# A change to a kernel

A Trainium2 kernel in Tile. Each change is traced through the code before it is run; then its result is given, and at the end why.

## The inputs

From the reference program:

~~~python
D_MODEL = 1024
BATCH = 1
SEQ = 128
DEPTH = 2
DEC_BATCH = 1
DEC_SEQ = 512
PAST_LEN = 128
GRID_W = 64
EPS = 1e-6
H_Q = 8
H_KV = 2
HEAD_DIM = 128
ATTN_W = H_Q * HEAD_DIM
KV_W = H_KV * HEAD_DIM
ROPE_THETA = 10000.0
Q_BLOCK = 128
D_INNER = 2 * D_MODEL
SSM_HEAD_DIM = 64
SSM_HEADS = D_INNER // SSM_HEAD_DIM
SSM_GROUPS = 4
SSM_STATE = 128
SSM_CONV = 3
SSM_CHUNK = 128
CONV_CH = D_INNER + 2 * SSM_GROUPS * SSM_STATE
D_FF = 2816
FFN_CONV = 3
IN_SIZES = (ATTN_W, KV_W, KV_W, D_INNER, CONV_CH, 2 * SSM_HEADS, D_MODEL, D_MODEL)
IN_W = ATTN_W + 2 * KV_W + D_INNER + CONV_CH + 2 * SSM_HEADS + 2 * D_MODEL
kernel_name = 'hybrid_dit_gqa_ssd_convffn_step'
_drawn_inputs = setup_inputs
def setup_inputs(seed: int = 0) -> dict:
    key = jax.random.key(seed)
    ks = jax.random.split(key, 26)
    f32 = jnp.float32
    def nrm(k, shape, s):
        return jax.random.normal(k, shape, f32) * s
    dt0 = jnp.exp(jax.random.uniform(ks[14], (DEPTH, 2, SSM_HEADS), f32, math.log(1e-3), math.log(1e-1)))
    return {
        'x_prompt': nrm(ks[0], (BATCH, SEQ, D_MODEL), 1.0),
        'x_sample': nrm(ks[1], (DEC_BATCH, DEC_SEQ, D_MODEL), 1.0),
        'c': nrm(ks[2], (DEC_BATCH, D_MODEL), 1.0),
        'cache_k': nrm(ks[3], (DEC_BATCH, DEPTH, PAST_LEN, H_KV, HEAD_DIM), 1.0),
        'cache_v': nrm(ks[4], (DEC_BATCH, DEPTH, PAST_LEN, H_KV, HEAD_DIM), 1.0),
        'state_ssd': nrm(ks[5], (DEC_BATCH, DEPTH, 2, SSM_HEADS, SSM_HEAD_DIM, SSM_STATE), 0.5),
        'c_ctx': nrm(ks[6], (D_MODEL,), 1.0),
        'w_mod': nrm(ks[7], (DEPTH, D_MODEL, 6 * D_MODEL), D_MODEL ** -0.5),
        'b_mod': nrm(ks[8], (DEPTH, 6 * D_MODEL), 0.01),
        'w_in': nrm(ks[9], (DEPTH, D_MODEL, IN_W), D_MODEL ** -0.5),
        'q_norm': 1.0 + nrm(ks[10], (DEPTH, HEAD_DIM), 0.02),
        'k_norm': 1.0 + nrm(ks[11], (DEPTH, HEAD_DIM), 0.02),
        'conv_w': nrm(ks[12], (DEPTH, SSM_CONV, CONV_CH), SSM_CONV ** -0.5),
        'conv_b': nrm(ks[13], (DEPTH, CONV_CH), 0.01),
        'dt_bias': dt0 + jnp.log(-jnp.expm1(-dt0)),
        'a_log': jnp.log(jax.random.uniform(ks[15], (DEPTH, 2, SSM_HEADS), f32, 1.0, 16.0)),
        'd_skip': 1.0 + nrm(ks[16], (DEPTH, SSM_HEADS), 0.02),
        'ssd_norm': 1.0 + nrm(ks[17], (DEPTH, D_INNER), 0.02),
        'w_attn_o': nrm(ks[18], (DEPTH, ATTN_W, D_MODEL), ATTN_W ** -0.5),
        'w_ssd_o': nrm(ks[19], (DEPTH, D_INNER, D_MODEL), D_INNER ** -0.5),
        'w_out': nrm(ks[20], (DEPTH, D_MODEL, D_MODEL), D_MODEL ** -0.5),
        'w_up': nrm(ks[21], (DEPTH, D_MODEL, 2 * D_FF), D_MODEL ** -0.5),
        'ffn_conv_w': nrm(ks[22], (DEPTH, FFN_CONV, 2 * D_FF), FFN_CONV ** -0.5),
        'ffn_conv_b': nrm(ks[23], (DEPTH, 2 * D_FF), 0.01),
        'w_down': nrm(ks[24], (DEPTH, D_FF, D_MODEL), D_FF ** -0.5),
    }
def setup_inputs(seed=0):
    import zlib
    import numpy as np
    out = dict(_drawn_inputs(seed))
    spreads = {}
    factors = {'cache_k': 4.022,
     'cache_v': 3.617,
     'q_norm': 8.0,
     'k_norm': 2.805,
     'conv_b': 4.295,
     'd_skip': 8.0,
     'ssd_norm': 5.975,
     'ffn_conv_b': 6.792}
    for name, (base, spread) in spreads.items():
        noise = np.random.default_rng([zlib.crc32(name.encode()), seed]).standard_normal(out[name].shape)
        drawn = base * np.exp(spread * noise) if base else spread * noise
        out[name] = __import__('jax').numpy.asarray(drawn.astype(out[name].dtype))
    for name, factor in factors.items():
        out[name] = (out[name] * factor).astype(out[name].dtype)
    return out
~~~

## The kernel

This version passes the check below. Parts that the changes do not touch are left out, as marked.

~~~python
import numpy as np
import concourse.bass as bass
import concourse.tile as tile
from concourse import mybir
from concourse._compat import with_exitstack
F32 = mybir.dt.float32
F32R = mybir.dt.float32r
BF16 = mybir.dt.bfloat16
U8 = mybir.dt.uint8
AF = mybir.ActivationFunctionType
ALU = mybir.AluOpType
AX = mybir.AxisListType
PSUM = bass.MemoryType.PSUM
DRAM = bass.MemoryType.DRAM
DEPTH = 2
P = 128
NT = 5
TOK = 640
# ... lines 19 to 30 stand in the diff
SCALE = 128.0 ** -0.5
NFF = 22
C_Q, C_K, C_Z, C_X, C_B, C_C, C_DT, C_GA, C_GS = 0, 1024, 1536, 3584, 5632, 6144, 6656, 6720, 7744
def col(c):
    return 0 if c == 0 else 130 + (c - 1) * P
def _mask(dims, cache={}):
    m = cache.get(dims)
# ... lines 38 to 51 left out
class _Tile:
    def __init__(self, tag, bufs):
        self.tag, self.bufs = tag, bufs
# ... lines 55 to 65 left out
class Flow:
# ... lines 67 to 81 left out
    def tile(self, pool, shape, dt, tag, name, bufs=1, dram=False):
        t = pool.tile(list(shape), dt, tag=tag, name=name, bufs=bufs)
        rec = _Tile(None if dram else tag, bufs)
        self.tiles[t.tensor.name] = rec
        return t
    def _region(self, ap):
# ... lines 88 to 91 left out
        if t.tag is None:
            return t, 0, 1, ap.offset, ap.offset + sum(s * (n - 1) for s, n in dims) + 1
        ps, pn = dims[0]
        p0, f0 = divmod(ap.offset, ps)
        m = _mask(tuple(dims[1:])) << f0
        if ap.space == PSUM:
            m = sum(1 << b for b in range(ps // 512) if m >> (512 * b) & ((1 << 512) - 1))
# ... lines 99 to 113 left out
    def record(self, lane, fn, call, args, kw):
# ... lines 115 to 132 left out
        for a in outs:
# ... lines 134 to 138 left out
            for lst in (t.writes, t.reads):
                keep = []
# ... lines 141 to 196 left out
    def issue(self):
# ... lines 198 to 218 left out
        def offer(i):
            lane, _, _, _, touched, _ = ops[i]
# ... lines 221 to 238 left out
        while done < n:
# ... lines 240 to 253 left out
            while coming[e] and coming[e][0][0] <= tb:
                _, i = heapq.heappop(coming[e])
                heapq.heappush(avail[e], (self.RANK[e][ops[i][5]], i))
            _, i = heapq.heappop(avail[e])
            _, _, cost, _, touched, _ = ops[i]
# ... lines 259 to 274 left out
            else:
                if e == "pe":
                    while tb >= (tick + 1) * self.TICK:
# ... lines 278 to 309 left out
def hybrid_step_kernel(
    ctx, tc, x_prompt, x_sample, cond_lat, cache_k, cache_v, state_ssd, cond_ctx, w_mod, b_mod, w_in,
    q_norm, k_norm, conv_w, conv_b, dt_bias, a_log, d_skip, ssd_norm, w_attn_o, w_ssd_o, w_out, w_up,
    ffn_conv_w, ffn_conv_b, w_down, consts, y_p, y_s, new_k, new_v, new_s,
):
    nc = tc.nc
    flow = Flow(nc)
    act, dve, pe, pool, dma = flow.act, flow.dve, flow.pe, flow.pool, flow.dma
    kp = ctx.enter_context(tc.tile_pool(name="kp", bufs=1))
    wp = ctx.enter_context(tc.tile_pool(name="wp", bufs=3))
    slabs = ctx.enter_context(tc.tile_pool(name="slabs", bufs=1))
    tmp = ctx.enter_context(tc.tile_pool(name="tmp", bufs=1))
    smp = ctx.enter_context(tc.tile_pool(name="smp", bufs=4))
    pf = ctx.enter_context(tc.tile_pool(name="pf", bufs=3, space=PSUM))
    pp = ctx.enter_context(tc.tile_pool(name="pp", bufs=1, space=PSUM))
    p1 = ctx.enter_context(tc.tile_pool(name="p1", bufs=2, space=PSUM))
    pq = ctx.enter_context(tc.tile_pool(name="pq", bufs=1, space=PSUM))
    dr = ctx.enter_context(tc.tile_pool(name="dr", bufs=1, space=DRAM))
    uid = [0]
# ... lines 329 to 336 stand in the diff
        c = "f" if flow.cls == "f" else "d"
        return flow.tile(tmp, shape, dt, "tmp" + c, nm("tmp"), NTMP[c])
    def t2(shape=(P, 512), dt=F32):
        return cv(shape, dt)
    def sm(n, tag=None, bufs=4, dt=F32):
        tag = tag or f"sm{n}{flow.cls}"
        return flow.tile(smp, [P, n], dt, tag, nm("sm"), bufs)
    def keep(shape, dt, tag):
        return flow.tile(kp, shape, dt, tag, nm(tag), 1)
    def ps2():
        return flow.tile(pp, [P, 2, 512], F32, "pp", nm("pp"), 1)
    def ps1():
        if flow.cls == "f":
            return flow.tile(pq, [P, 512], F32, "pq", nm("pq"), 1)
        return flow.tile(p1, [P, 512], F32, "p1", nm("p1"), 2)
    def psf():
        return flow.tile(pf, [P, 512], F32, "pf", nm("pf"), 3)
    def scratch(name, shape, dt=F32):
        return flow.tile(dr, shape, dt, name, name, 1, dram=True)
    def mm(out, lhsT, rhs, start, stop):
        pe.matmul(out, lhsT=lhsT, rhs=rhs, start=start, stop=stop)
    def bc(ap, shape):
        return ap.to_broadcast(list(shape))
    cst = keep([P, 3 * P], F32, "cst")
    ident, trif, trib = cst[:, 0:P], cst[:, P:2 * P], cst[:, 2 * P:3 * P]
    mask = keep([P, P], U8, "mask")
    ones = keep([P, P], F32, "ones")
    dve.memset(ones, 1.0)
    neghalf = keep([P, 8], F32, "neghalf")
    dve.memset(neghalf, -0.5)
    pick = keep([P, 2, 2], F32R, "pick")
    def emit_consts():
# ... lines 369 to 373 left out
        for k in range(2):
            act.copy(pick[:, k, k:k + 1], ones[:, 0:1])
    cT = keep([P, 2, 8], F32, "cT")
    def emit_cond():
# ... lines 378 to 385 left out
        act.activation(ctan, pc[:, 0:16], AF.Tanh, scale=0.5)
        dve.tensor_scalar(craw, pc[:, 0:16], 0.5, None, ALU.mult)
        dve.scalar_tensor_tensor(cT.rearrange("p a b -> p (a b)"), ctan, 1.0, craw, ALU.add, ALU.mult)
    modrow, attn_s, x_s, bm_s, row_s, sz_s, tg_s, ga_s, pb_s, y_sc = [], [], [], [], [], [], [], [], [], []
    for l in range(DEPTH):
        modrow.append(scratch(f"modrow{l}", [2, 6144]))
        attn_s.append(scratch(f"attn{l}", [2, NT, P, 512]))
        x_s.append(scratch(f"xs{l}", [4, NT, P, 512]))
        bm_s.append(scratch(f"bm{l}", [4, P, 3, PADW]))
        row_s.append(scratch(f"row{l}", [4, NT, 2, 8, P]))
        sz_s.append(scratch(f"sz{l}", [4, NT, P, 512]))
        tg_s.append(scratch(f"tg{l}", [4, NT, P, 512]))
        ga_s.append(scratch(f"ga{l}", [2, NT, P, 512]))
        pb_s.append(scratch(f"pb{l}", [2, NT, P, 512]))
        y_sc.append(scratch(f"y{l}", [4, NT, P, 512]))
    xres = scratch("xres", [NT, 2, P, 512])
    def wraw(parts, wide):
        r = slabd([P, 2048]) if wide else flow.tile(wp, [P, 2048], F32, "wr", nm("wr"), 2)
        o = 0
        for ap in parts:
            a, b = ap.shape[1], ap.shape[2]
# ... lines 407 to 409 left out
    def wprep(parts, wide=False):
        if callable(parts):
            return parts()
        parts, scales = parts if isinstance(parts, tuple) else (parts, None)
        r, n = wraw(parts, wide) if wide != 2 else (None, 2048)
        hi = flow.tile(wp, [P, 2048], F32R, "wh", nm("wh"), 3)
        lo = flow.tile(wp, [P, 2048], F32R, "wl", nm("wl"), 3)
        if wide == 2:
            for j in range(4):
                o = slice(j * 512, j * 512 + 512)
# ... lines 420 to 423 left out
                act.copy(hi[:, o], t)
                dve.tensor_sub(lo[:, o], t, hi[:, o].bitcast(F32))
        elif scales is None:
            act.copy(hi[:, 0:n], r[:, 0:n])
            dve.tensor_sub(lo[:, 0:n], r[:, 0:n], hi[:, 0:n].bitcast(F32))
        else:
            for j, w in enumerate(scales()):
                o = slice(j * 512, j * 512 + 512)
                act.mul(hi[:, o], r[:, o], w)
                dve.scalar_tensor_tensor(lo[:, o], r[:, o], w, hi[:, o].bitcast(F32), ALU.mult, ALU.subtract)
        return hi, lo
    def w_feat(w, l, c0, n=256, k0=0, kn=8):
        return [w[l, k0 * P:(k0 + kn) * P, c0:c0 + n].rearrange("(k p) f -> p k f", p=P)]
    def w_tok(w, l, c0, k0, kn=4):
        return [w[l, k0 * P:(k0 + kn) * P, c0:c0 + 512].rearrange("(k p) f -> p k f", p=P)]
    def split(hi, lo, src):
        act.copy(hi, src)
        dve.tensor_sub(lo, src, hi.bitcast(F32))
    def tok_major(units, xT, ks):
        ps = psf()
        n = len(ks)
        for a, kt in enumerate(ks):
            uh, ul = units[a // 4]
            wh = uh[:, (a % 4) * 512:(a % 4) * 512 + 512]
            wl = ul[:, (a % 4) * 512:(a % 4) * 512 + 512]
            xh, xl = xT(0, kt), xT(1, kt)
            mm(ps, xh, wh, a == 0, False)
            mm(ps, xl, wh, False, False)
            mm(ps, xh, wl, False, a == n - 1)
# ... lines 453 to 472 stand in the diff
                    split(pieces[4 * i + 2 * r], pieces[4 * i + 2 * r + 1], t)
                tiles.append(lambda a, kt, i=i: pieces[4 * i + 2 * (kt // 4) + a][:, kt % 4, :])
        return tiles, load
    def feat_half(unit, cw, o, xT, n):
        ps = psf()[:, 0:n]
        uh, ul = unit
        for kt in range(8):
            wh = uh[:, kt * cw + o:kt * cw + o + P]
            wl = ul[:, kt * cw + o:kt * cw + o + P]
            xh, xl = xT(0, kt), xT(1, kt)
            mm(ps, wh, xh, kt == 0, False)
            mm(ps, wh, xl, False, False)
# ... lines 485 to 501 stand in the diff
        def raw(self, k):
            j, b = int(k[0]) - 1, int(k[1]) - 1
            return self.R[j][:, :, b * TH:b * TH + TH]
        def part(self, k, src=None):
            x = self.X[k]
            if k == "12":
                for i in range(2):
                    split(x[0][i], x[1][i], self.raw(k)[:, 2 * i:2 * i + 2])
# ... lines 510 to 528 stand in the diff
                return x[a][kt // 2][:, kt % 2, :] if isinstance(x, list) else x[:, a, kt % 4, :]
            return of
    class Sums:
        def __init__(self, parts):
            r, _ = wraw(parts, False)
            v = r.rearrange("p (j k i c) -> p j k i c", j=2, k=4, i=2)
            hl = [[flow.tile(wp, [P, 4, 4, P], F32R, n, nm(n), 3) for n in ("wh", "wl")] for _ in range(2)]
            def put(t, o, n, src):
                h, l = hl[t][0][:, o:o + n], hl[t][1][:, o:o + n]
                src = src if n > 1 else src.unsqueeze(1)
                split(h, l, src)
# ... lines 540 to 556 left out
    def product(ps, w, x, start):
        wh, wl = w
        for k in range(4):
            for j, (w, b) in enumerate(((wh, 0), (wh, 1), (wl, 0))):
# ... lines 561 to 564 left out
    def halves(raw):
        return (slice(0, P), raw[:, 1:P + 1]), (slice(P, TH), raw[:, P + 3:TH + 3])
    behind = []
    def catch_up():
        while behind:
            behind.pop(0)()
    def win_unit(W, X, bufs, taps, done):
        W, X = W.w, X.X
        a, c = psf()[:, 0:TH], psf()[:, 0:TH]
        flow.cls = "d"
        ta, tb = cv((P, 2, TH)), cv((P, 2, TH))
        b = flow.tile(p1, [P, 512], F32, "p1", nm("p1"), 2)[:, 0:TH]
        flow.cls = "f"
# ... lines 578 to 582 left out
        def conv(k, raw, cc):
            w0, w1, w2, bias = taps(k)
            act.activation(cc, raw[:, 1:COLS + 1], AF.Identity, scale=w1, bias=bias)
            conv_taps(raw, cc, w0, w2)
            done(k)
        product(a, W["a11"], X["11"], True)
        now(act.copy, p1c, a)
        product(c, W["s1"], X["t1"], True)
        now(act.copy, p5c, c)
        catch_up()
        product(a, W["s2"], X["t2"], False)
        now(act.copy, u2, a)
        product(b, W["a12"], X["21"], True)
        r0, c0 = bufs(0)
        for src, dst in halves(r0):
            now(dve.tensor_add, dst, p1c[:, src], b[:, src])
        product(c, W["s4"], X["22"], False)
        now(dve.tensor_add, r0[:, TH + 3:COLS + 1], u2, c)
        product(a, W["s3"], X["t3"], False)
        now(act.copy, u3, a)
        conv(0, r0, c0)
        def rest():
            product(a, W["a22"], X["t4"], False)
            r1, c1 = bufs(1)
            dve.scalar_tensor_tensor(r1[:, TH + 3:COLS + 1], u3, -1.0, p5c, ALU.mult, ALU.subtract)
# ... lines 608 to 610 left out
        behind.append(rest)
    def rstd_of(ss, n, scale, eps=EPS):
        pool.tensor_scalar(ss, ss, scale, eps, ALU.mult, ALU.add)
        pool.tensor_tensor(ss, ss, neghalf[:, 0:n], op=ALU.pow)
    def norm_x(xh, xns, junk):
# ... lines 616 to 621 left out
        for n in range(2):
            dve.tensor_scalar(xns[n], xh[n], ss, None, ALU.mult)
    def norm_T(xn, ps=None):
        ps = flow.tile(p1, [P, 512], F32, "p1", nm("p1"), 2) if ps is None else ps
        for k in range(4):
            pe.transpose(ps[:, k * P:(k + 1) * P], xn[:, k * P:(k + 1) * P], ident)
        return ps.rearrange("p (k t) -> p k t", k=4)
    def norm_mod(src, h, i, n, modT, hT, on_act):
        cnd = 1 if i == 0 else 0
        for k in range(4):
            sc = modT[:, cnd, 8 + 4 * n + k:9 + 4 * n + k]
            sh = modT[:, cnd, 4 * n + k:4 * n + k + 1]
            if on_act:
# ... lines 635 to 651 stand in the diff
        dma.dma_start(modrow[l][:, m * 512:(m + 1) * 512], br[0:2, :])
    def mw():
        return t2() if flow.cls == "m" else flow.tile(tmp, [P, 512], F32, "mw", nm("mw"), 1)
    def mod_bias(l, m):
        br = mw()
        dma.dma_start(br[0:2, :], bc(b_mod[l:l + 1, m * 512:(m + 1) * 512], [2, 512]))
        return br
    def mod_gen(l, m):
        acc = [flow.tile(tmp, [P, 512], F32, "macc", nm("macc"), 2) for _ in range(2)]
        for kt in range(8):
            w = mw()
            dma.dma_start(w, w_mod[l, kt * P:(kt + 1) * P, m * 512:(m + 1) * 512])
            for cnd in range(2):
                s = cT[:, cnd, kt:kt + 1]
                if kt == 0:
                    dve.tensor_scalar(acc[cnd], w, s, None, ALU.mult)
                else:
                    dve.scalar_tensor_tensor(acc[cnd], w, s, acc[cnd], ALU.mult, ALU.add)
            yield
        ps = ps1()
        for cnd in range(2):
            hi, lo = t2(dt=F32R), t2(dt=F32R)
            split(hi, lo, acc[cnd])
# ... lines 675 to 679 left out
    def beside(n=1):
        for _ in range(n):
            while side and next(side[0], 0) == 0:
                side.pop(0)
    def mod_T_first(ws):
        t = sm(32, "modT", 2).rearrange("p (a b) -> p a b", a=2)
        cs = sm(32, "modT", 2, F32R).rearrange("p (k r a) -> p k r a", k=8, r=2)
        split(cs[:, :, 0, :], cs[:, :, 1, :], cT.rearrange("p a k -> p k a"))
        for n in range(2):
            for m in range(2):
                us = ws[4 * n + 2 * m:4 * n + 2 * m + 2]
                ps = psf()
                for kt in range(8):
                    for r in range(2):
                        w = us[kt // 4][r][:, (kt % 4) * 512:(kt % 4) * 512 + 512]
                        mm(ps[0:4, :], cs[:, kt].rearrange("p r a -> p (r a)"), w, kt + r == 0, kt + r == 8)
                flow.cls = "d"
                rows = t2() if n else flow.tile(tmp, [P, 512], F32, "macc", nm("macc"), 2)
# ... lines 698 to 700 left out
                act.copy(rows[0:4, :], ps[0:4, :])
                pt = flow.tile(p1, [P, 512], F32, "p1", nm("p1"), 2)
# ... lines 703 to 705 left out
                dve.tensor_reduce(tv, pt[:, 0:24].rearrange("p (k r a) -> p a k r", k=4, r=3), AX.X, ALU.add)
# ... lines 707 to 709 left out
    def mod_T(l, which):
# ... lines 711 to 716 left out
        ps = ps1()
        pe.transpose(ps[:, 0:32], r[0:32, :], ident[0:32, 0:32])
        t = sm(32, "modT", 2).rearrange("p (a b) -> p a b", a=2)
        act.copy(t.rearrange("p a b -> p (a b)"), ps[:, 0:32])
        dve.tensor_scalar(t[:, :, 8:16], t[:, :, 8:16], 1.0, None, ALU.add)
        return t
    def gate_bc(l, which, n):
        res = []
        for cnd in range(2):
            g = t2()
            o = which * 3072 + 2048 + n * 512
            dma.dma_start(g, bc(modrow[l][cnd:cnd + 1, o:o + 512], [P, 512]))
            res.append(g)
        return res
# ... lines 731 to 744 stand in the diff
    def silu2(raw, cc):
        raw = raw[:, 0:COLS]
        act.activation(raw, cc, AF.Tanh)
        dve.scalar_tensor_tensor(cc, raw, 1.0, cc, ALU.add, ALU.mult)
    pending = []
    def later(fn):
        old = list(pending)
# ... lines 752 to 760 left out
    def add(specs, fn):
        items.append((specs, fn))
    def small_tables(l, S):
# ... lines 764 to 767 left out
        ps = ps1()
        pe.transpose(ps[:, 0:112], r[0:112, :], ident[0:112, 0:112])
        S["nw"] = keep([P, 16], F32, "nw")
        act.copy(S["nw"], ps[:, 96:112])
        S["cw"] = keep([P, 4, 24], F32, "cw")
# ... lines 773 to 779 left out
        ps = ps1()
        pe.transpose(ps[:, 0:88], ra[0:88, :], ident[0:88, 0:88])
        pe.transpose(ps[:, 88:176], rb[0:88, :], ident[0:88, 0:88])
        S["fw"] = keep([P, 4, 2, NFF], F32, "fw")
        v = ps[:, 0:176].rearrange("p (i a j) -> p i a j", i=4, a=2)
        act.copy(S["fw"].rearrange("p i a j -> p (i a j)"), ps[:, 0:176])
        S["dtb"] = keep([64, 1], F32, "dtb")
        dma.dma_start(S["dtb"], dt_bias[l].rearrange("d (h o) -> (d h) o", o=1))
        S["ea"] = keep([P, 64], F32, "ea")
        dma.dma_start(S["ea"], bc(a_log[l].rearrange("d h -> (d h)").unsqueeze(0), [P, 64]))
        act.activation(S["ea"], S["ea"], AF.Exp)
        S["dsk"] = keep([P, 32], F32, "dsk")
        dma.dma_start(S["dsk"], bc(d_skip[l:l + 1, :], [P, 32]))
    def rope_tables(l, S):
        rp = slabd([P, 20, P])
        S["rope"] = rp
        qs, kn = rp[:, 16, :], rp[:, 17, :]
        dma.dma_start(qs, bc(q_norm[l:l + 1, :], [P, P]))
        dma.dma_start(kn, bc(k_norm[l:l + 1, :], [P, P]))
        dve.tensor_scalar(qs, qs, SCALE, None, ALU.mult)
# ... lines 800 to 802 left out
        for a, w in ((0, qs), (1, kn)):
            dve.tensor_mul(rp[:, 8 * a:8 * a + 4, :], cs, bc(w.unsqueeze(1), [P, 4, P]))
# ... lines 805 to 811 left out
    Ss = [{} for _ in range(DEPTH)]
    def layer(l):
        S = Ss[l]
# ... lines 815 to 871 left out
                ps = tok_major(ws, tile_h(S["hT"], i), range(8))
# ... lines 873 to 882 left out
        def q_item(g):
            def fn(ws):
# ... lines 885 to 890 left out
                for i in range(NT):
                    ps = tok_major(ws, tile_h(S["hT"], i), range(8))
                    q = qk_normed(ps, 0, 4, i, 0)
                    pt = transpose_to(q, 4)
                    if i == 0:
                        act.copy(qc, pt)
                    else:
                        o = slice((i - 1) * P, i * P)
                        split(qT[0][:, :, o], qT[1][:, :, o], pt)
            return fn
        def attn_out(o, g, i):
            t = t2()
            act.copy(t, o)
            dma.dma_start(attn_s[l][g, i], t)
        def attn_gen(g):
# ... lines 906 to 912 left out
            dve.tensor_reduce(mx, sv, AX.X, ALU.max, negate=True)
            pr = t2((P, 4, P))
            for h in range(4):
                act.activation(pr[:, h, :], sv[:, h, :], AF.Exp, bias=mx[:, h:h + 1], accum_out=sums[:, h:h + 1])
            dve.reciprocal(sums, sums)
            dve.scalar_tensor_tensor(pr, pr, 0.5, bc(sums.unsqueeze(2), [P, 4, P]), ALU.mult, ALU.mult)
            pT = t2()
            act.copy(pT, transpose_to(pr, 4).rearrange("p h d -> p (h d)"))
# ... lines 921 to 924 left out
            for t in range(4):
                q0 = t * P
                pr = []
                for h in range(4):
                    pr.append(cv((P, TOK)))
# ... lines 930 to 938 left out
                    act.activation(
                        pr[h].rearrange("p (a b) -> p a b", a=2), s[:, :, 0:HT], AF.Exp,
                        bias=mx, accum_out=sums,
                    )
                    dve.reciprocal(sums, sums)
                    dve.tensor_scalar(pr[h], pr[h], sums, 0.5, ALU.mult, ALU.mult)
                    beside()
                o = ps1()
                for kt in range(NT):
                    pt = ps1()
                    for h in range(4):
                        pe.transpose(pt[:, h * P:(h + 1) * P], pr[h][:, kt * P:(kt + 1) * P], ident)
                    ph, pl = t2(dt=F32R), t2(dt=F32R)
                    split(ph, pl, pt)
                    vh = V[:, kt, g * P:(g + 1) * P]
                    vl = V[:, 5 + kt, g * P:(g + 1) * P]
                    mm(o, vh, ph, kt == 0, False)
                    mm(o, vh, pl, False, False)
                    mm(o, vl, ph, False, kt == NT - 1)
                    if kt % 2 == 0:
                        beside()
                attn_out(o, g, t + 1)
                yield
        def dt_item(ws):
# ... lines 963 to 971 stand in the diff
                pe.transpose(pt[:, c * 64:(c + 1) * 64], raw[0:64, col(c):col(c) + P], ident[0:64, 0:64])
# ... lines 973 to 982 stand in the diff
            act.copy(x, pt[:, 0:n])
            u = arr()
            act.activation(u, pt[:, 0:n], AF.Abs)
            act.activation(u, u, AF.Exp, scale=-1.0)
            s = arr()
            dve.tensor_scalar(s, u, 2.0, None, ALU.add)
# ... lines 989 to 992 left out
            dve.tensor_scalar(w, u, 1.0 / 19, None, ALU.mult)
            for d in (17, 15, 13, 11, 9, 7, 5, 3):
                dve.scalar_tensor_tensor(w, w, 1.0 / d, u, ALU.add, ALU.mult)
            dve.scalar_tensor_tensor(w, w, 1.0, s, ALU.add, ALU.mult)
            dve.tensor_scalar(w, w, 2.0, None, ALU.mult)
# ... lines 998 to 1003 left out
            dve.scalar_tensor_tensor(da, dt, -1.0, bc(S["ea"].unsqueeze(1), [P, NT, 64]), ALU.mult, ALU.mult)
            pc = ps1()
            pcv = pc[:, 0:n].rearrange("p (c d h) -> p c d h", c=NT, d=2)
            for d, tr in ((0, trif), (1, trib)):
                mm(pc[:, d * 160:(d + 1) * 160], tr, da[:, :, 32 * d:32 * d + 32], True, True)
# ... lines 1009 to 1011 left out
            for d in range(2):
                act.copy(cum[:, :, d, :], pc[:, d * 160:(d + 1) * 160].rearrange("p (c h) -> p c h", c=NT))
# ... lines 1014 to 1023 left out
            for c in range(NT):
                pr = ps1()
                mm(pr[0:64, 0:256], da[:, c, :], cst[:, P:3 * P], True, True)
                act.copy(rb[0:32, c, :], pr[0:32, 0:P])
                act.copy(rb[32:64, c, :], pr[32:64, P:2 * P])
# ... lines 1029 to 1033 left out
        def to_tok(cc, dst):
            for c0, n in ((0, 3), (3, 2)):
                pt = ps1()
                for c in range(n):
                    pe.transpose(pt[:, c * P:(c + 1) * P], cc[:, col(c0 + c):col(c0 + c) + P], ident)
                act.copy(dst[:, c0:c0 + n, :], pt[:, 0:n * P].rearrange("p (c f) -> p c f", c=n))
        def xbc_conv(unit, cw_, o, j):
            w = S["cw"]
            raw, cc = conv_bufs()
            for h in range(2):
                ps = feat_half(unit, cw_, o, part_h(S["hT"], h), HALF[h])
                conv_in(raw, cc, ps, h, w[:, 1, j:j + 1], w[:, 3, j:j + 1])
            conv_taps(raw, cc, w[:, 0, j:j + 1], w[:, 2, j:j + 1])
            silu2(raw, cc)
            return cc
        def x_item(g, u):
            def fn(ws):
                for a in range(2):
                    jj = 2 * u + a
                    cc = xbc_conv(ws[0], 256, a * P, 4 * g + jj)
                    def out(cc=cc, jj=jj):
                        st = cv((P, NT, P))
                        to_tok(cc, st)
# ... lines 1057 to 1059 left out
        def bc_item(g):
            def fn(ws):
                cc = xbc_conv(ws[0], P, 0, 16 + g)
                dma.dma_start(bm_s[l][g, :, 0, 0:COLS], cc)
                def out(cc=cc):
                    st = cv((P, NT, P))
                    to_tok(cc, st)
                    dma.dma_start(bm_s[l][g, :, 2, 0:TOK], st.rearrange("p c f -> p (c f)"))
                later(out)
                cc = xbc_conv((ws[0][0][:, 1024:2048], ws[0][1][:, 1024:2048]), P, 0, 20 + g)
                dma.dma_start(bm_s[l][g, :, 1, 0:COLS], cc)
                flush()
            return fn
        def z_item(g):
            def fn(ws):
                for i in range(NT):
                    ps = tok_major(ws, tile_h(S["hT"], i), range(8))
                    tz = t2()
                    act.activation(tz, ps, AF.Tanh, scale=0.5)
                    dve.scalar_tensor_tensor(tz, tz, 1.0, ps, ALU.add, ALU.mult)
                    dma.dma_start(sz_s[l][g, i], tz)
            return fn
        def gate_item(u):
            def fn(ws):
                for i in range(NT):
                    ps = tok_major(ws, tile_h(S["hT"], i), range(8))
                    tg = t2()
                    act.activation(tg, ps, AF.Tanh, scale=0.5)
# ... lines 1088 to 1093 left out
        def ssd_gen(g):
            hs = slice(8 * g, 8 * g + 8)
            def hd(t, c, d):
                return t[:, c, 32 * d + 8 * g:32 * d + 8 * g + 8]
            if g == 0:
                S["ssq"] = keep([P, NT, 4], F32, "ssq")
            def x_chunk(c):
# ... lines 1101 to 1107 stand in the diff
            Bf, Cf, Bt = raw[:, 0, :], raw[:, 1, :], raw[:, 2, 0:TOK].rearrange("p (c n) -> p c n", c=NT)
            pa, pb = ps1(), ps1()
            for c in range(NT):
                o = col(c)
                dst = pb[:, 0:P] if c == 0 else pa[:, (c - 1) * P:c * P]
                mm(dst, Bf[:, o:o + P], Cf[:, o:o + P], True, True)
            s = slice(0, COLS)
            act.copy(bm[:, 0, s], Cf[:, s])
            dve.tensor_sub(bm[:, 1, s], Cf[:, s], Bf[:, s])
            cb = cv((P, NT, P))
            act.copy(cb[:, 0, :], pb[:, 0:P])
            act.copy(cb[:, 1:5, :], pa.rearrange("p (c f) -> p c f", c=4))
            dg = cv((P, NT, P))
            cbd = sm(5)
            dve.tensor_mul(dg, cb, bc(ident.unsqueeze(1), [P, NT, P]))
            dve.tensor_reduce(cbd, dg, AX.X, ALU.add)
            e2 = sm(40, "e2", 2).rearrange("p (a b) -> p a b", a=NT)
            dve.tensor_mul(e2, S["dt"][:, :, 32 + 8 * g:40 + 8 * g], bc(cbd.unsqueeze(2), [P, NT, 8]))
            dve.tensor_add(e2, e2, bc(S["dsk"][:, hs].unsqueeze(1), [P, NT, 8]))
# ... lines 1127 to 1129 left out
            def xdd(x, c, d):
                t = t2((P, 8, 64))
                dve.tensor_mul(t, heads(x), bc(hd(S["dd"], c, d).unsqueeze(2), [P, 8, 64]))
                return t.rearrange("p h q -> p (h q)")
            x = x_chunk(0)
            for d in range(2):
# ... lines 1136 to 1140 left out
                act.copy(st, ps.rearrange("p (q n) -> p q n", q=4))
                dma.dma_start(new_s[0, l, d, hs].rearrange("(q t) p n -> (t p) q n", t=2), st)
            yield
            hb = slabd([P, 5, 512])
            def init(d, dst):
                t = t2((P, 4, P))
                dma.dma_start(t, state_ssd[0, l, d, hs].rearrange("(q t) p n -> (t p) q n", t=2))
                act.copy(dst, transpose_to(t, 4).rearrange("p h d -> p (h d)"))
            def advance(x, c, d, old, new):
# ... lines 1150 to 1152 left out
                dve.tensor_mul(
                    new.rearrange("p (h q) -> p h q", h=8), old.rearrange("p (h q) -> p h q", h=8),
                    bc(hd(S["et"], c, d).unsqueeze(2), [P, 8, 64]),
                )
                dve.tensor_add(new, new, ps)
# ... lines 1158 to 1163 left out
            def tail(c, y):
                pt = transpose_to(y.rearrange("p (k f) -> p k f", k=4), 4)
                t = t2((P, 4, P))
                act.copy(t, pt)
                dma.dma_start(y_sc[l][g, c], t.rearrange("p k t -> p (k t)"))
            put_off = None
            for c in range(NT):
                x = x_chunk(c)
                R = slabd([P, 2, 8, P])
# ... lines 1173 to 1235 left out
        def ssd_oA_item(n):
            def fn(ws):
                for i in range(NT):
                    ps = tok_major(ws, S["yA"][i], range(8))
                    t = t2()
                    act.copy(t, ps)
# ... lines 1242 to 1247 left out
        def ssd_oB_item(n):
            def fn(ws):
                if n == 0:
                    rs = sm(NT, "rs", 1)
                    S["rs"] = rs
                    dve.tensor_reduce(rs, S["ssq"], AX.X, ALU.add)
                    rstd_of(rs, NT, 1.0 / (4 * 2048))
                    dve.tensor_scalar(rs, rs, 0.25, None, ALU.mult)
                    S["mT"] = [[slabd([P, 4, TOK], F32R) for _ in range(2)] for _ in range(2)]
                mT = S["mT"]
                for i in range(NT):
# ... lines 1259 to 1262 left out
                    ps = tok_major(ws, S["yB"][i], range(8))
                    dve.tensor_add(pb, ps, pb)
                    dve.scalar_tensor_tensor(pb, tg, 1.0, pb, ALU.add, ALU.mult)
                    dve.scalar_tensor_tensor(ga, pb, S["rs"][:, i:i + 1], ga, ALU.mult, ALU.add)
                    def out(ga=ga, i=i):
                        pt = transpose_to(ga.rearrange("p (k t) -> p k t", k=4), 4)
                        o = slice(i * P, (i + 1) * P)
                        split(mT[0][n][:, :, o], mT[1][n][:, :, o], pt)
# ... lines 1271 to 1273 left out
        def x_update(i, n, ps, g, first, out=None):
# ... lines 1275 to 1280 left out
        def w_out_item(n):
            def fn(ws):
# ... lines 1283 to 1285 left out
                if n == 1:
                    S["h2"] = Blocks() if l in WIN else new_hT()
                for i in range(NT):
                    ps = tok_major(ws, tile_of(S["mT"], i * P), range(8))
                    x, t = x_update(i, n, ps, g, l == 0)
                    if n == 1:
                        norm_tile(x_load(i, 0, False), x, t, i, S["modT2"], S["h2"])
                        if l in WIN and i == 2:
                            S["h2"].part("11")
                            S["h2"].part("21")
                if l in WIN and n == 1:
                    S["h2"].part("12")
                    S["h2"].part("22")
# ... lines 1299 to 1316 stand in the diff
                        if h == 0:
                            for src, dst in halves(raw):
                                act.copy(dst, ps[:, src])
                        else:
                            act.copy(raw[:, TH + 3:COLS + 1], ps)
                            act.activation(
                                cc, raw[:, 1:COLS + 1], AF.Identity, scale=f[:, 1, s, j:j + 1], bias=f[:, 3, s, j:j + 1]
                            )
                    else:
                        ps = feat_half(ws[s], 256, a * P, part_h(S["h2"], h), HALF[h])
                        conv_in(raw, cc, ps, h, f[:, 1, s, j:j + 1], f[:, 3, s, j:j + 1])
                    if h == 1:
                        conv_taps(raw, cc, f[:, 0, s, j:j + 1], f[:, 2, s, j:j + 1])
                        gated(a, s)
                def gated(a, s):
                    if s == 1:
                        k = jl + a
# ... lines 1334 to 1342 stand in the diff
                        if isinstance(ws[s], Sums):
                            win_unit(
                                ws[s], S["h2"], lambda a, s=s: new(a, s),
                                lambda a, s=s: [f[:, r, s, j0 + a:j0 + a + 1] for r in range(4)],
                                lambda a, s=s: gated(a, s),
                            )
                        else:
# ... lines 1350 to 1352 left out
                                    catch_up()
                    return
                if p == 0 and jl == 0:
                    seq = [(a, s, h) for h in range(2) for a in range(2) for s in range(2)]
                else:
                    seq = [(a, s, h) for a in range(2) for s in range(2) for h in range(2)]
                for a, s, h in seq:
# ... lines 1360 to 1367 stand in the diff
                if last and n == 1 and l + 1 < DEPTH:
# ... lines 1369 to 1375 stand in the diff
                        out = y_p[0, :, s] if i == 0 else y_s[0, (i - 1) * P:i * P, s]
                    x, t = x_update(i, n, ps, g, False, out)
                    if last and n == 1 and l + 1 < DEPTH:
                        norm_tile(x_load(i, 0, False), x, t, i, state["modT1"], state["hT"])
            return fn
        def run_gen(key, make, n):
            def fn(_):
# ... lines 1383 to 1385 left out
                for _i in range(n):
                    next(S[key], None)
                flow.cls = "f"
            return fn
        def begin(ws):
            S["last"] = len(flow.ops) - 2
            S["hT"] = new_hT()
            xh = [x_load(0, n, True) for n in range(2)]
            norm_x(xh, xh, t2())
            for n, S["m1"] in enumerate(mod_T_first(ws)):
                norm_mod(norm_T(xh[n], ps1()), xh[n].rearrange("p (k t) -> p k t", k=4), 0, n, S["m1"], S["hT"], n == 0)
        begin.early = True
        def start(_):
            if l == 0:
                flow.hold = S["last"]
                for i in range(1, NT):
                    norm_tile(x_load(i, 0, True), x_load(i, 1, True), t2(), i, S["m1"], S["hT"])
                    if i == 1:
                        rope_tables(l, S)
                side.extend(mod_gen(0, m) for m in range(4, 10))
            else:
                S["hT"] = state["hT"]
        def mod_item(lw, m):
            def fn(_):
                flow.cls = "m"
                for _ in mod_gen(lw, m):
# ... lines 1412 to 1414 left out
        def mods_next(m):
            if l + 1 < DEPTH and m < 12:
                mod_item(l + 1, m)
        if l == 0:
            add([w_tok(w_mod, 0, 1024 * m + 512 * n, 4 * u) for n in range(2) for m in range(2) for u in range(2)], begin)
        add([], start)
        two = lambda w, c0: [w_tok(w, l, c0, 0), w_tok(w, l, c0, 4)]
        add(two(w_in, C_K), kv_item)
        if l == 0:
            add([], lambda _: (emit_consts(), small_tables(l, S)))
# ... lines 1425 to 1448 left out
        def w_norm(n, k0):
            return w_tok(w_ssd_o, l, 512 * n, k0), lambda: [S["nw"][:, k0 + j:k0 + j + 1] for j in range(4)]
        oa = [([w_norm(n, 0), w_norm(n, 4)], ssd_oA_item(n)) for n in range(2)]
        order = z + gt + ao + oa
        if l == 0:
            add([], lambda _: beside(100))
        ns = 4 * 8
        done = 0
        for k, it in enumerate(order):
# ... lines 1458 to 1461 left out
            while done < tgt:
                g = done // 8
                add([], run_gen(("ssd", g), lambda g=g: ssd_gen(g), 1))
                done += 1
        for n in range(2):
            add([w_norm(n, 8), w_norm(n, 12)], ssd_oB_item(n))
        for n in range(2):
            add(two2(l, n), w_out_item(n))
        mi = 0
# ... lines 1471 to 1492 stand in the diff
                    mi += 1
    def two2(l, n):
        return [w_tok(w_out, l, 512 * n, 0), w_tok(w_out, l, 512 * n, 4)]
    for l in range(DEPTH):
        layer(l)
    AHEAD = 2
    specs = [s for sp, _ in items for s in sp]
# ... lines 1500 to 1503 left out
    for sp, fn in items:
        want = min(len(specs), used + len(sp) + (0 if hasattr(fn, "early") else AHEAD))
        while nxt < want and nxt < used + max(3, len(sp)):
            ready.append(wprep(specs[nxt], (1, 1, 1, 1, 1, 0, 0, 2)[nxt] if nxt < 8 else 0))
            nxt += 1
        ws = ready[used:used + len(sp)]
        used += len(sp)
        fn(ws)
    with tc.manual_schedule():
        flow.issue()
_INS = [
    'x_prompt', 'x_sample', 'c', 'cache_k', 'cache_v', 'state_ssd', 'c_ctx', 'w_mod', 'b_mod', 'w_in', 'q_norm',
    'k_norm', 'conv_w', 'conv_b', 'dt_bias', 'a_log', 'd_skip', 'ssd_norm', 'w_attn_o', 'w_ssd_o', 'w_out', 'w_up',
    'ffn_conv_w', 'ffn_conv_b', 'w_down',
# ... lines 1518 to 1527 left out
    after = (i[:, None] > i[None, :]).astype(np.float32)
# ... lines 1529 to 1541 left out
def kernel(**inputs):
# ... lines 1543 to 1547 left out
    for name, a in ins:
        a = np.ascontiguousarray(a)
        arrays[f"in_{name}_dram"] = a
        args.append(nc.dram_tensor(f"in_{name}_dram", a.shape, mybir.dt.from_np(a.dtype), kind="ExternalInput").ap())
    for i, (shape, dtype) in enumerate(_OUTS):
        dt = mybir.dt.from_np(np.dtype(dtype))
        args.append(nc.dram_tensor(f"out_{i}_dram", shape, dt, kind="ExternalOutput").ap())
# ... lines 1555 to 1558 left out
~~~

## The check

Each version is built for the chip and then run in the instruction-level simulator with its race detector on. The run must end, and the outputs must be finite and agree with the reference within bounds. A version can fail by a data race, a semaphore race, a deadlock, NaN or inf, wrong values, a read of memory that it has not written, or a refusal by the build. The simulator fills memory that was never written with NaN and refuses most reads of bytes that still belong to an earlier tile. Tile gives a tile its slot at its first write; tiles of one tag take their slots in the order in which the code first writes them, while other ready work may be reordered; a deadlock over slots is found when the kernel is built.

## Change 1, to the kernel above

~~~diff
--- before.py
+++ after.py
@@ -19,12 +19,14 @@
 HT = 320
 COLS = 642
 PADW = 644
-HALF = (256, 384)
+HALF = (386, 256)
+HOFF = (0, 386)
 DM = 1024
 EPS = 1e-6
-NSLABD = 7
+NSLABD = 6
 WIN = (1,)
 WINS = (0,)
+CH = [(6, 6, 6, 4) if l in WIN else (8, 8, 6) for l in range(DEPTH)]
 TH = 320
 NACT = 4
 NTMP = {"f": 7, "d": 7}
@@ -329,8 +331,8 @@
     def nm(s):
         uid[0] += 1
         return f"{s}_{uid[0]}"
-    def slab(shape, dt=F32):
-        return flow.tile(slabs, shape, dt, "slab", nm("slab"), 4)
+    def slab(h, shape, dt=F32):
+        return flow.tile(slabs, shape, dt, f"slab{h}", nm("slab"), 2)
     def slabd(shape, dt=F32):
         return flow.tile(slabs, shape, dt, "slabd", nm("slab"), NSLABD)
     def cv(shape=(P, PADW), dt=F32):
@@ -453,20 +455,21 @@
         return ps
     def tile_of(qT, c0):
         return lambda a, kt: qT[a][kt // 4][:, kt % 4, c0:c0 + P]
+    def part(i):
+        return (0, col(i)) if i < 3 else (1, col(i) - HOFF[1])
     def tile_h(hT, i):
-        return lambda a, kt: hT[a][kt // 4][:, kt % 4, i * P:(i + 1) * P]
-    def padded(t, b, o=0):
-        if b == 0:
-            return t[:, o:o + 2 * P + 4].rearrange("p (a t) -> p a t", a=2)[:, :, 0:P]
-        return t[:, o + col(2):o + COLS].rearrange("p (a t) -> p a t", a=3)
+        h, o = part(i)
+        return lambda a, kt: hT[a][h][:, kt, o:o + P]
     def tok_load(src, q0):
         pieces = []
         tiles = []
         def load(n):
             for _ in range(n):
                 i = len(tiles)
-                t = (slab if i < 4 else slabd)([P, 4, 4, P], F32R)
-                pieces.extend(t[:, j] for j in range(4))
+                while len(pieces) < 4 * i + 4:
+                    h, k = (0, 6) if len(pieces) < 12 else (1, 4)
+                    t = slab(h, [P, k, 4, P], F32R)
+                    pieces.extend(t[:, j] for j in range(k))
                 for r in range(2):
                     t = t2((P, 4, P))
                     dma.dma_start(t.rearrange("p k t -> p (k t)"), src[q0 + r, i])
@@ -485,17 +488,18 @@
             mm(ps, wl, xh, False, kt == 7)
         return ps
     def part_h(hT, b):
-        o = slice(0, HALF[0]) if b == 0 else slice(HALF[0], TOK)
-        return lambda a, kt: hT[a][kt // 4][:, kt % 4, o]
+        return lambda a, kt: hT[a][b][:, kt, :]
     def new_hT():
         res = []
         for _ in range(2):
-            res.append([slab([P, 4, TOK], F32R) for _ in range(2)])
+            pair = [slab(h, [P, 8, HALF[h]], F32R) for h in range(2)]
+            pool.memset(pair[0][:, :, P:P + 2].bitcast(F32), 0.0)
+            res.append(pair)
         return res
     class Blocks:
         def __init__(self):
             self.R = [slabd([P, 4, TOK]) for _ in range(2)]
-            self.X = {k: slab([P, 2, 4, TH], F32R) for k in ("11", "21", "22")}
+            self.X = {k: slab(h, [P, 2, 4, TH], F32R) for k, h in (("11", 0), ("21", 0), ("22", 1))}
             flow.cls = "d"
             self.X["12"] = [[t2((P, 2, TH), F32R) for _ in range(2)] for _ in range(2)]
             flow.cls = "f"
@@ -510,19 +514,18 @@
                 return
             split(x[:, 0], x[:, 1], self.raw(k) if src is None else src)
         def sums(self):
-            tr = slabd([P, 2, 4, TH])
             for k in ("t1", "t2", "t3"):
                 self.X[k] = slabd([P, 2, 4, TH], F32R)
-            self.X["t4"] = slab([P, 2, 4, TH], F32R)
-            dve.tensor_sub(tr[:, 0], self.raw("11"), self.raw("12"))
-            self.part("t1", tr[:, 0])
-            dve.scalar_tensor_tensor(tr[:, 1], tr[:, 0], -1.0, self.raw("22"), ALU.mult, ALU.subtract)
-            self.part("t2", tr[:, 1])
-            t3, t4 = self.raw("12"), self.raw("21")
-            dve.tensor_sub(t3, self.raw("22"), t3)
-            self.part("t3", t3)
-            dve.scalar_tensor_tensor(t4, tr[:, 1], -1.0, t4, ALU.mult, ALU.subtract)
-            self.part("t4", t4)
+            self.X["t4"] = slab(1, [P, 2, 4, TH], F32R)
+            b11, b12, b21, b22 = (self.raw(k) for k in ("11", "12", "21", "22"))
+            dve.tensor_sub(b11, b11, b12)
+            self.part("t1", b11)
+            dve.tensor_sub(b12, b22, b12)
+            self.part("t3", b12)
+            dve.scalar_tensor_tensor(b22, b11, -1.0, b22, ALU.mult, ALU.subtract)
+            self.part("t2", b22)
+            dve.scalar_tensor_tensor(b21, b22, -1.0, b21, ALU.mult, ALU.subtract)
+            self.part("t4", b21)
         def cols(self, b):
             def of(a, kt):
                 x = self.X[f"{kt // 4 + 1}{b + 1}"]
@@ -635,17 +638,18 @@
                 act.activation(h[:, k, :], src[:, k, :], AF.Identity, scale=sc, bias=sh)
             else:
                 dve.tensor_scalar(h[:, k, :], src[:, k, :], sc, sh, ALU.mult, ALU.add)
-        if not isinstance(hT, Blocks):
-            o = slice(i * P, (i + 1) * P)
-            split(hT[0][n][:, :, o], hT[1][n][:, :, o], h)
+        if isinstance(hT, Blocks):
+            return
+        b, o = part(i)
+        ks = slice(4 * n, 4 * n + 4)
+        split(hT[0][b][:, ks, o:o + P], hT[1][b][:, ks, o:o + P], h)
     def norm_tile(x0, x1, t, i, modT, hT):
         xns = [x0, t]
         norm_x([x0, x1], xns, t)
         for n in range(2):
+            h = xns[n].rearrange("p (k t) -> p k t", k=4)
             if isinstance(hT, Blocks):
                 h = hT.R[n][:, :, i * P:(i + 1) * P]
-            else:
-                h = xns[n].rearrange("p (k t) -> p k t", k=4)
             norm_mod(norm_T(xns[n]), h, i, n, modT, hT, n == 0)
     def mod_rows(l, m, ps, br):
         dve.tensor_add(br[0:2, :], ps[0:2, :], br[0:2, :])
@@ -731,14 +735,12 @@
     def conv_bufs():
         raw, cc = cv()[:, 0:COLS + 2], cv()[:, 0:COLS]
         pool.memset(raw[:, 0:1], 0.0)
-        pool.memset(raw[:, P + 1:P + 3], 0.0)
-        pool.memset(cc[:, P:P + 2], 0.0)
         pool.memset(raw[:, COLS + 1:COLS + 2], 0.0)
         return raw, cc
     def conv_in(raw, cc, ps, h, w1, b):
-        ps = ps.rearrange("p (a t) -> p a t", t=P)
-        act.activation(padded(cc, h), ps, AF.Identity, scale=w1, bias=b)
-        act.copy(padded(raw, h, 1), ps)
+        o = HOFF[h]
+        act.activation(cc[:, o:o + HALF[h]], ps, AF.Identity, scale=w1, bias=b)
+        act.copy(raw[:, 1 + o:1 + o + HALF[h]], ps)
     def conv_taps(raw, cc, w0, w2):
         dve.scalar_tensor_tensor(cc, raw[:, 0:COLS], w0, cc, ALU.mult, ALU.add)
         dve.scalar_tensor_tensor(cc, raw[:, 2:2 + COLS], w2, cc, ALU.mult, ALU.add)
@@ -963,9 +965,7 @@
             raw = cv()
             for h in range(2):
                 ps = feat_half(ws[0], P, 0, part_h(S["hT"], h), HALF[h])
-                act.activation(
-                    padded(raw[0:64], h), ps[0:64].rearrange("p (a t) -> p a t", t=P), AF.Identity, bias=S["dtb"]
-                )
+                act.activation(raw[0:64, HOFF[h]:HOFF[h] + HALF[h]], ps[0:64, :], AF.Identity, bias=S["dtb"])
             flow.cls = "d"
             pt = ps1()
             for c in range(NT):
@@ -973,10 +973,8 @@
             n = NT * 64
             def arr():
                 return t2()[:, 0:n]
-            kar = slabd([P, 5, NT, 64])
-            kn = iter(range(5))
             def karr(tag):
-                return kar[:, next(kn)]
+                return keep([P, NT, 64], F32, tag)
             def fl(t):
                 return t.rearrange("p a b -> p (a b)")
             x = arr()
@@ -1101,7 +1099,7 @@
                 t = t2()
                 dma.dma_start(t, x_s[l][g, c])
                 return t
-            bm = slabd([P, 4, COLS], F32R)
+            bm = slabd([P, 4, PADW], F32R)
             raw = bm.bitcast(F32)
             dma.dma_start(raw[:, 0:2, 0:COLS], bm_s[l][g, :, 0:2, 0:COLS])
             dma.dma_start(raw[:, 2, 0:TOK], bm_s[l][g, :, 2, 0:TOK])
@@ -1299,18 +1297,25 @@
                     S["h2"].sums()
             return fn
         def up_item(p, jl):
-            j0 = 8 * p + jl
+            j0 = sum(CH[l][:p]) + jl
             def fn(ws):
                 if jl == 0:
-                    nq = 2 if 8 * p + 4 < NFF else 1
-                    S["g", p] = [[slabd([P, 4, COLS], F32R) for _ in range(nq)] for _ in range(2)]
-                gs = S["g", p]
+                    if l in WIN:
+                        S["g", p] = [slabd([P, 2, 2, COLS], F32R) for _ in range(CH[l][p] // 2)]
+                    else:
+                        nq = 2 if CH[l][p] > 4 else 1
+                        S["g", p] = [[slabd([P, 4, PADW], F32R) for _ in range(nq)] for _ in range(2)]
+                gp = S["g", p]
+                def gs(a, k):
+                    if l in WIN:
+                        return gp[k // 2][:, a, k % 2:k % 2 + 1]
+                    return gp[a][k // 4][:, k % 4:k % 4 + 1]
                 f = S["fw"]
                 bufs = {}
                 def half(a, s, h):
                     j = j0 + a
                     if h == 0:
-                        bufs[a, s] = conv_bufs()
+                        new(a, s)
                     raw, cc = bufs[a, s]
                     if l in WIN:
                         ps = feat_half(ws[s], 256, a * P, S["h2"].cols(h), TH)
@@ -1334,9 +1339,11 @@
                         (raw, cc), cu = bufs[a, 1], bufs[a, 0][1]
                         act.activation(raw[:, 0:COLS], cc, AF.Silu)
                         dve.tensor_mul(cc, raw[:, 0:COLS], cu)
-                        split(gs[0][k // 4][:, k % 4, :], gs[1][k // 4][:, k % 4, :], cc)
+                        split(gs(0, k)[:, :, 0:COLS], gs(1, k)[:, :, 0:COLS], cc.unsqueeze(1))
                 def new(a, s):
                     bufs[a, s] = conv_bufs()
+                    if l in WIN:
+                        pool.memset(bufs[a, s][0][:, P + 1:P + 3], 0.0)
                     return bufs[a, s]
                 if any(isinstance(w, Sums) for w in ws):
                     for s in range(2):
@@ -1360,8 +1367,13 @@
                     half(a, s, h)
             return fn
         def down_item(p, n):
-            ks = range(min(8, NFF - 8 * p))
-            last = 8 * p + 8 >= NFF
+            ks = range(CH[l][p])
+            last = p == len(CH[l]) - 1
+            def g_of(i):
+                gp = S["g", p]
+                if l in WIN:
+                    return lambda a, kt: gp[kt // 2][:, a, kt % 2, col(i):col(i) + P]
+                return tile_of(gp, col(i))
             def fn(ws):
                 catch_up()
                 g = gate_bc(l, 1, n)
@@ -1369,7 +1381,7 @@
                     state["modT1"] = mod_T(l + 1, 0)
                     state["hT"] = new_hT()
                 for i in range(NT):
-                    ps = tok_major(ws, tile_of(S["g", p], col(i)), ks)
+                    ps = tok_major(ws, g_of(i), ks)
                     out = None
                     if last and l + 1 == DEPTH:
                         s = slice(n * 512, n * 512 + 512)
@@ -1471,22 +1483,22 @@
         if l == 0:
             mod_item(0, 10)
             mod_item(0, 11)
-        for p in range(3):
-            nk = min(8, NFF - 8 * p)
+        for p, nk in enumerate(CH[l]):
+            k0 = sum(CH[l][:p])
             for jl in range(0, nk, 2):
-                j = 8 * p + jl
+                j = k0 + jl
                 us = [w_feat(w_up, l, P * j, 256), w_feat(w_up, l, P * (NFF + j), 256)]
                 if l in WIN and p + jl > 0:
                     us = [(lambda u=u: Sums(u)) if s in WINS else u for s, u in enumerate(us)]
                 add(us, up_item(p, jl))
                 mods_next(mi)
                 mi += 1
-            if p == 2:
+            if p == len(CH[l]) - 1:
                 mods_next(mi)
                 if l + 1 < DEPTH:
                     add([], lambda _: (small_tables(l + 1, Ss[l + 1]), rope_tables(l + 1, Ss[l + 1])))
             for n in range(2):
-                specs = [w_tok(w_down, l, 512 * n, 8 * p + k, min(4, nk - k)) for k in range(0, nk, 4)]
+                specs = [w_tok(w_down, l, 512 * n, k0 + k, min(4, nk - k)) for k in range(0, nk, 4)]
                 add(specs, down_item(p, n))
                 if p < 2:
                     mods_next(mi)
~~~

### Trace

1. Hunks in order.
- `HALF` becomes (386, 256), with `HOFF`. `NSLABD` goes from 7 to 6. `CH` gives chunks (8,8,6) for layer 0 and (6,6,6,4) for layer 1.
- Tag "slab" (4 slots) splits into "slab0" and "slab1" (2 slots each).
- `tile_h`, `part`, `part_h` and `new_hT` get a padded layout plus a pool memset, and `tok_load` spreads its pieces over slab0 and slab1 tiles. `padded` is removed.
- `Blocks` tags change, and `sums` works in place in R.
- `norm_mod` stores through `part`. `norm_tile` is reshuffled.
- `conv_bufs` drops the gap memsets. `conv_in` and `dt_item` write contiguous ranges.
- `karr` moves from a slabd tile to `keep`. `bm` widens to PADW.
- `up_item`, `down_item` and the chunk loop follow `CH`. `new` gets a gap memset in layer 1.

2. Padded columns. `col` gives 0, 130, 258, 386, 514. `part(0)`=(0,0), `part(2)`=(0,258), ending at 386=`HALF[0]`. `part(3)`=(1,0) and `part(4)`=(1,128), ending at 256. Every store and read is inside its tile. Are columns 128 and 129 of half 0 written before `feat_half` reads all 386? `pool.memset(pair[0][:, :, P:P + 2].bitcast(F32), 0.0)` runs for both hi and lo, over all 8 k. The rest comes from `split(hT[0][b][:, ks, o:o + P], ...)` with ks 0:4 and 4:8. All 8 × 386 values are covered.

3. PSUM. A product of 386 fp32 columns takes 1544 bytes of a 2048-byte bank, so it fits. `psf()[:, 0:n]` still has one group per bank. The pools total 3+2+2+1 = 8 banks, unchanged.

4. Convolution borders, layer 0. `conv_in` h=0 writes raw 1..386 and cc 0..385; h=1 writes raw 387..642 and cc 386..641. Raw 129 and 130 receive the product of zeros, which is 0. Raw 0 and 643 are memset. Tap `raw[:, 2:2 + COLS]` ends at 643, which is written. The cc gap now holds the bias plus taps, finite. Can the gap leak? `to_tok`, `mm(dst, Bf[:, o:o + P], ...)` and `g_of` all slice at `col(..)` with width 128, so they skip it.

5. Borders, layer 1, `up_item`. `halves` writes raw 1..128 and 131..322, then TH+3..642. The gap 129..130 is memset in `new`, which both `half` (h==0) and the `win_unit` lambda call. `xbc_conv` and `dt_item` in layer 1 read S["hT"] from `new_hT`, so they use the zero columns of step 2. The cc gap is written by the full-width activation from `raw[:, 1:COLS + 1]`. Covered.

6. `dt_item`: raw[0:64] gets 0..385 and 386..641. The transposes read at `col(c)` with width 128. Shapes match `ps[0:64, :]`.

7. `sums` in place. Old: tr0=11−12, tr1=−tr0−22, t3=22−12, t4=−tr1−21. New: b11=11−12; b12=22−b12 while b22 is still original; b22=−b11−b22; b21=−b22−b21. Is b22 overwritten before t3 reads it? No, t3 comes first. The splits "11", "21", "12" and "22" precede `sums()` in the code, and Tile orders the later overwrites behind them. The same values result. Output and input coincide exactly on VectorE, with no shifted overlap.

8. `tok_load` pieces. i=0 allocates slab0 with 6 pieces; i=1 needs 8, so a second slab0 gives 12; i=2 needs 12, none; i=3 allocates slab1 (16); i=4 allocates slab1 (20). That is two tiles per tag, matching 2 slots. Piece index 4i+2r+{0,1} peaks at 19. The i=1 pieces straddle both slab0 tiles, but each piece is a separate [P,4,P] view, so the indexing holds.

9. Could straddling deadlock a staggered reload? The calls to `load` are left out. If the next source's tile 0 is loaded after the old tile 0, its first write waits for the old i=1 reads. Those reads need weights and a PSUM slot, not the new tile. The loads hold "tmp" slots meanwhile, 7 per class. A residual risk, with no cycle in the printed lines.

10. slab0 and slab1 lifetimes. `new_hT` takes 2+2. Layer 0's h2 is allocated in `w_out_item(1)`, after yB's last reader in `ssd_oB_item`. state["hT"] is made in the last down item, after all up items. Blocks: "11" and "21" in slab0, "22" and "t4" in slab1, 2+2. All fit.

11. slabd with 6 slots. `w_out` in layer 1: mT 4 + R 2 = 6, exactly. Then t1, t3 and t2 take slots as mT is freed after the last product, and R is freed after `sums`. Up p=0: t 3 + g 3 = 6. g of p=1 needs down p=0 finished, which is earlier in the code and has called `catch_up()`. The removed `tr` would have made 7 with mT freed late. Layer 0: g takes at most 4, plus rope makes 5. The first wide raw tiles number 5. During the scan, the removed `kar` tile and the removed fifth `tok_load` tile offset the lost slot. The allocations of kT, V and qT are left out, so that phase cannot be totalled.

12. Space. Old slabs: 4×10240 + 7×10272 = 112864 bytes. New: 2×12352 + 2×10240 + 6×10304 = 107008. Five kept arrays of 1280 add 6400 if all tags differ: 113408, growth 544 bytes. The full total cannot be formed because other tiles are left out. The `karr` tag strings are also left out; equal tags with one slot would be the hazard, and nothing printed shows that.

13. Chunks. Layer 1: k0 = 0, 6, 12, 18; sum 22 = NFF; all even. Down specs are widths 4+2 for six and 4 for four; `tok_major` uses `units[a // 4]`, a ≤ 5. `last` is p==3. WIN `gs` gives [P,1,COLS], matching `cc.unsqueeze(1)`; `g_of` reads `gp[kt // 2][:, a, kt % 2, ...]`, the same place. Layer 0 takes `tile_of(gp, col(i))` over PADW tiles. `mods_next` counts in layer 0 are unchanged because `CH[0]` equals the old chunks.

14. Weight lookahead. An up item with Sums still prepares at most three specs. At p=3 the down item has one spec, and its lookahead covers only the other down item. No longer chain appears.

15. `bm` at PADW: reads and writes stay at 0:COLS or 0:TOK, all filled by the two loads. Pool memsets touch only SBUF, so GpSimd is legal.

16. Weighing. No printed line yields a fault. The riskiest new access is the 386-column read across the gap in `feat_half`, closed by the memset in `new_hT`. The remaining doubt is slabd occupancy with 6 slots, the unseen `load` calls and the 544 bytes. The forecast is a pass, with deadlock or a space refusal as the alternatives.

Verdict before the run: it passes the check (chance of passing: 77 in 100).

### Result

The version passed the check.

## Why change 1 passed

A near version read memory that it had not written, or went out of bounds:

~~~text
RuntimeError: Attempt to read data for sbuf tensor tmp_3614_3718 (id: 2607) accessed memory that's potentially conflicting with
  - tmp_3583_3687 (line 85, id: 2581)
~~~

From that version to this one:

~~~diff
--- before.py
+++ after.py
@@ -1316,5 +1316,5 @@
                     j = j0 + a
                     if h == 0:
-                        bufs[a, s] = conv_bufs()
+                        new(a, s)
                     raw, cc = bufs[a, s]
                     if l in WIN:
@@ -1343,4 +1343,6 @@
                 def new(a, s):
                     bufs[a, s] = conv_bufs()
+                    if l in WIN:
+                        pool.memset(bufs[a, s][0][:, P + 1:P + 3], 0.0)
                     return bufs[a, s]
                 if any(isinstance(w, Sums) for w in ws):
~~~

Removing the gap memset from `conv_bufs` is safe only where something else writes raw columns 129 and 130. On the `conv_in` path the padded `hT` holds zeros at columns 128 and 129, and `act.copy(raw[:, 1 + o:1 + o + HALF[h]], ps)` carries them into raw 1..386 and 387..642 without a break.

The up items of layer 1 do not use `conv_in`. `Blocks` holds 640 unpadded tokens, and `halves` writes raw 1..128 and 131..322, then the second half writes 323..642. The activation over `raw[:, 1:COLS + 1]` still reads 129 and 130. In the passing version `new` writes them with `pool.memset(bufs[a, s][0][:, P + 1:P + 3], 0.0)`, and `half` now calls `new(a, s)`, so both the plain path and `win_unit` are covered.

The near version lacks exactly these lines: `half` calls `conv_bufs()` and `new` has no memset. Its message reports a read of `tmp_3614_3718` that meets bytes of `tmp_3583_3687`. Both are tiles of the "tmp" kind that `cv` makes, so the pair is likely a fresh raw buffer and the earlier tile of its slot. The deciding rule, that the simulator refuses most reads of bytes still belonging to an earlier tile, comes from the stated check and the message.

On a chip. No chip run of this version is shown, and a pass in the simulator leaves that open.

The trace in hindsight. The forecast was right. Step 5 decided it: it counted the columns that `halves` leaves out, named the memset in `new`, and saw that both callers reach it. Step 4 closed the `conv_in` path. Step 16 ranked the 386-column read in `feat_half` as the riskiest access, whereas the near version broke at the layer 1 gap of step 5. Recounted: 386 fp32 columns are 1544 bytes, the slabs come to 112864 against 107008 bytes, and growth is 544 bytes with five kept arrays. Steps 9, 11 and 12 rested partly on left-out lines (the `load` calls, the kT, V and qT allocations, the `karr` tags); the pass settles for the simulator and the build that they cause no deadlock, space refusal or wrong reuse.

To carry over. When a shared helper stops clearing padding because one producer now writes it, list every caller of the helper and count the columns each one writes against the columns later read.
